# A change to a kernel

A Trainium2 kernel in raw Bass. Each change is traced through the code before it is run; then its result is given, and at the end why.

## The inputs

From the reference program:

~~~python
D_MODEL = 1024
BATCH = 1
SEQ = 128
DEPTH = 2
DEC_BATCH = 1
DEC_SEQ = 512
PAST_LEN = 128
GRID_W = 64
N_MIXERS = 2
N_DA = (DEPTH + 1) // 2
N_ML = DEPTH // 2
DA_HEADS = 8
DA_DK = 64
DA_DV = 2 * DA_DK
DA_QK = DA_HEADS * 2 * DA_DK
DA_V = DA_HEADS * DA_DV
ML_HEADS = 4
ML_DK = D_MODEL // 2 // ML_HEADS
ML_DV = D_MODEL // ML_HEADS
ML_QK = ML_HEADS * ML_DK
ML_V = ML_HEADS * ML_DV
ML_GATES = 2 * 2 * ML_HEADS
ML_IN = 2 * ML_QK + 2 * ML_V + ML_GATES
ML_CHUNK = 64
CONV_W = 3
D_FF = 2816
Q_BLOCK = 128
ROPE_THETA = 10000.0
ALPHA = (2 * DEPTH) ** 0.25
BETA = (8 * DEPTH) ** -0.25
EPS = 1e-5
kernel_name = 'hybrid_diffattn_mlstm_dit_step'
~~~

The reference program's inputs, by name, type and shape:

~~~text
x_prompt: float32 [1, 128, 1024]
x_sample: float32 [1, 512, 1024]
c: float32 [1, 1024]
cache_k: float32 [1, 1, 128, 8, 2, 64]
cache_v: float32 [1, 1, 128, 8, 128]
state_C: float32 [1, 1, 2, 4, 128, 256]
state_n: float32 [1, 1, 2, 4, 128]
state_m: float32 [1, 1, 2, 4]
c_ctx: float32 [1024]
ada_w: float32 [2, 1024, 6144]
ada_b: float32 [2, 6144]
ln_g: float32 [2, 2, 1024]
ln_b: float32 [2, 2, 1024]
da_w_qkv: float32 [1, 1024, 3072]
da_lam: float32 [1, 4, 64]
da_subln: float32 [1, 128]
da_w_o: float32 [1, 1024, 1024]
ml_w_in: float32 [1, 1024, 3088]
ml_conv_w: float32 [1, 3, 1024]
ml_conv_b: float32 [1, 1024]
ml_b_gate: float32 [1, 16]
ml_norm_w: float32 [1, 4, 256]
ml_w_out: float32 [1, 1024, 1024]
ffn_w_up: float32 [2, 1024, 5632]
ffn_conv_w: float32 [2, 3, 5632]
ffn_conv_b: float32 [2, 5632]
ffn_w_down: float32 [2, 2816, 1024]
~~~

## The kernel

This version passes the check below. Parts that the changes do not touch are left out, as marked.

~~~python
import math
from contextlib import ExitStack
import numpy as np
import concourse.bass as bass
from concourse import mybir
F32 = mybir.dt.float32
F32R = mybir.dt.float32r
ALU = mybir.AluOpType
ACT = mybir.ActivationFunctionType
AX = mybir.AxisListType
P = 128
D = 1024
KT = D // P
# ... lines 14 to 19 left out
GH = DFF // P // 2
# ... lines 21 to 24 left out
DEPTH = 2
ALPHA = (2 * DEPTH) ** 0.25
EPS = 1e-5
LAM_INIT = 0.8 - 0.6 * math.exp(-0.3 * 0)
QSCALE = DK ** -0.5
KSCALE = MDK ** -0.5
NMOD = 6 * KT
NB = 10
# ... lines 33 to 39 stand in the diff
V_FCW = V_LNB + DEPTH * 2 * KT
V_FCB = V_FCW + DEPTH * 2 * 3 * 2 * GH
V_MCW = V_FCB + DEPTH * 2 * 2 * GH
V_MCB = V_MCW + 3 * KT
V_SUB = V_MCB + KT
# ... lines 45 to 50 left out
NV = V_COND + 2 * KT
# ... lines 52 to 108 left out
ML_ORDER = [at for _, at in sorted((_ml_unit(what, h), 6 * h + c) for h in range(ML_HEADS)
                                   for c, what in enumerate(("q", "k", "v0", "v1", "o0", "o1")))]
GCOL = ((0, 4), (32, 12), (64, 0), (96, 8))
def hybrid_step(nc, a, o):
    ctx = ExitStack()
    with ctx:
        def sb(name, shape, dt=F32, scope=ctx):
            return scope.enter_context(nc.sbuf_tensor(name, shape, dt))
        def ps(name, shape, scope=ctx):
            return scope.enter_context(nc.psum_tensor(name, shape, F32))
        def sem(name):
            return ctx.enter_context(nc.semaphore(name))
# ... lines 121 to 126 left out
        vec = sb("vec", [P, NV])
        ident = sb("ident", [P, P])
        ones = sb("ones", [P, P])
        mean_w = sb("mean_w", [P, P])
        cond = sb("cond", [P, KT, 2])
        mods = sb("mods", [P, DEPTH * NMOD, 2])
# ... lines 133 to 135 left out
        xb = sb("xb", [P, KT])
        nst = sb("nst", [P, 2, ML_HEADS])
        mst = sb("mst", [P, 1])
        sx = sb("sx", [P, TP + 2])
        ss = sb("ss", [P, TP])
# ... lines 141 to 147 stand in the diff
            fus = [sb(f"fus{k}", [P, TP + 2], F32, s) for k in range(2)]
            fcv = [sb(f"fcv{k}", [P, TP], F32, s) for k in range(2)]
            fsg = sb("fsg", [P, TP], F32, s)
            fpr = sb("fpr", [P, TP], F32, s)
            sqj = [sb(f"sqj{k}", [P, TP], F32, s) for k in range(2)]
            with ExitStack() as g:
# ... lines 154 to 165 stand in the diff
            Qh = [sb(f"Qh{k}", [P, TP], F32R, s) for k in range(2)]
            Ql = [sb(f"Ql{k}", [P, TP], F32R, s) for k in range(2)]
            KW = TP - 2 + PAST
            Kh = [sb(f"Kh{k}", [P, KW], F32R, s) for k in range(2)]
            Kl = [sb(f"Kl{k}", [P, KW], F32R, s) for k in range(2)]
# ... lines 171 to 221 left out
        pj = [ps(f"pj{k}", [P, 2, 512]) for k in range(1)]
        with ExitStack() as s:
            pj.append(ps("pj1", [P, 2, 512], s))
            st_mu = ps("st_mu", [P, 2, 512], s)
# ... lines 226 to 238 stand in the diff
            psO = ps("psO", [P, 512], s)
        with ExitStack() as s:
            mS = ps("mS", [P, 2, 512], s)
            mT = ps("mT", [P, 2, 512], s)
            mO = ps("mO", [P, 2, 512], s)
        vec_in, const_in, perm_in, rope_in, ckv_in = (
            sem(n) for n in ("vec_in", "const_in", "perm_in", "rope_in", "ckv_in"))
        w_landed = [sem(f"w_landed{k}") for k in range(2)]
        w_hi, w_lo = sem("w_hi"), sem("w_lo")
        tile_done = sem("tile_done")
        pj_copied = sem("pj_copied")
        pj_added = sem("pj_added")
        aw_landed = [sem(f"aw_landed{k}") for k in range(AS)]
        xin = [sem(f"xin{j}") for j in range(KT)]
        fw_landed = [sem(f"fw_landed{k}") for k in range(FS)]
        fw_used, frow_copied, frow_turned = sem("fw_used"), sem("frow_copied"), sem("frow_turned")
        mods_ready = sem("mods_ready")
        mur_ready, side_ready = sem("mur_ready"), sem("side_ready")
# ... lines 257 to 263 stand in the diff
            sem(n) for n in ("sx_ready", "mu_done", "musq_ready", "sq_ready", "ss_ready", "va_done", "var_ready", "rstd_ready",
                             "rstd_psum", "xn_ready"))
        conv_ready, silu_ready, prod_ready, g_hi, g_ready = (
            sem(n) for n in ("conv_ready", "silu_ready", "prod_ready", "g_hi", "g_ready"))
        out_done, y_ready = sem("out_done"), sem("y_ready")
        lam_prod, lam_exp = sem("lam_prod"), sem("lam_exp")
        sc_done, nmax_ready, exp_ready, att_ready = (sem(n) for n in ("sc_done", "nmax_ready", "exp_ready", "att_ready"))
        t_full, t_free = sem("t_full"), sem("t_free")
        at_hi = sem("at_hi")
        roped, qk_hi, qk_ready, v_hi = (sem(n) for n in ("roped", "qk_hi", "qk_ready", "v_hi"))
        kv_out = [sem("k_out"), sem("v_out")]
        ck_split, sc_part = sem("ck_split"), sem("sc_part")
        ckc_hi = sem("ckc_hi")
        o_full, o_free, osq_ready, onorm, rms_ready = (
            sem(n) for n in ("o_full", "o_free", "osq_ready", "onorm", "rms_ready"))
        (wg_in, wg_clear, tri_in, wgh_ready, wg_ready, g_done, g_copied, ax_ready, ln_ready, lf_ready, a_ready, gm_ready, gx_ready,
         gq_ready, ab_ready, mt_full, mt_free, ms_done, ma_ready, mk_ready, me_ready, mat_hi, mo_full, mo_free,
         msq_ready, mrstd, mconv, msilu, mq_hi, ml_split, mc_hi, c0_in, c0_split, mv_full, mv_hi, mv_lo, c_out, mout_done, sig_ready) = (
            sem(n) for n in (
# ... lines 283 to 286 left out
        block = ctx.enter_context(nc.Block())
        def U(v):
            return v // 2, v % 2
        def loop(eng, n, body):
            with eng.Fori(0, n) as i:
                body(i)
        @block.sync
        def _(sp):
            sp.dma_start(vec[:, :], a["vecs"]).then_inc(vec_in, 16)
            sp.dma_start(ident[:, :], a["mats"][:, 0]).then_inc(const_in, 16)
# ... lines 297 to 300 left out
            def load_ada(units):
                for u in units:
                    if u >= AS:
                        sp.wait_ge(aw_used, u - AS + 1)
                    sp.dma_start(awr[u % AS][:, :, :].rearrange("p a n -> p (a n)"), a["w_ada"][u]).then_inc(aw_landed[u % AS], 16)
            def load_block(n, first=False):
                for k in range(FS):
                    if not first:
                        sp.wait_ge(fw_used, 4 * n + k - 3)
                    sp.dma_start(fwr[k][:, :, :].rearrange("p a n -> p (a n)"), a["w_ada"][bass.ds(4 * NB + 4 * n + k, 1)].rearrange(
                        "a p n -> p (a n)")).then_inc(fw_landed[k], 16)
            def load_qkv(v):
                load(a["w_qkv"][v], v // 2, v % 2, D, first=v < 2)
            def load_run(w, base, n, width, at=0):
                def body(i):
                    load_pair(w, base, i, width, at)
                loop(sp, n // 2, body)
            def load_pair(w, base, i, width, at):
                for k in range(2):
                    load(w[bass.ds(2 * i + k + at, 1)].rearrange("a p n -> p (a n)"), base // 2 + i, k, width)
# ... lines 321 to 334 left out
            load_ada(range(39, 4 * NB))
            load_qkv(5)
            load_run(a["w_qkv"], 6, 3 * DA_HEADS - 6, D, at=6)
            load_run(a["w_wo"], U_WO, KT, D)
            def load_ffn(layer, base):
                for half in range(2):
                    b = base + half * (2 * GH + KT)
                    at = (2 * layer + half) * 2 * GH
                    if layer:
                        load_run(a["w_up"], b, 2 * GH, D, at=at)
                    else:
                        for i in range(3):
                            load_pair(a["w_up"], b, i, D, at)
                        if half == 0:
                            sp.wait_ge(tile_done, b + 3)
                        load_block(7 * half, first=half == 0)
                        with sp.Fori(3, 9) as i:
                            load_pair(a["w_up"], b, i, D, at)
                            load_block(i + (7 * half - 2))
                        for i in range(9, GH):
                            load_pair(a["w_up"], b, i, D, at)
                    load_run(a["w_dn"], b + 2 * GH, KT, WMAX, at=(2 * layer + half) * KT)
# ... lines 357 to 359 left out
            for v, at in enumerate(ML_ORDER):
                load(a["w_mlin"][at], (U_MLIN + v) // 2, v % 2, D)
# ... lines 362 to 373 left out
        @block.gpsimd
        def _(pool):
            nc.gpsimd.memset(ones[:, :], 1.0)
            nc.gpsimd.memset(mean_w[:, :], 1.0 / D).then_inc(ones_ready, 1)
            def split_run(base, n, width):
                def body(i):
                    for k in range(2):
                        pool.wait_ge(w_hi, base + 2 * i + k + 1)
                        nc.gpsimd.tensor_tensor(wlo[k][:, 0:width], wraw[k][:, 0:width],
                                                whi[k][:, 0:width].bitcast(F32), ALU.subtract).then_inc(w_lo, 1)
                loop(pool, n // 2, body)
            def split_ffn(base, n, first):
                b = base + 2 * GH + KT
                for j in range(KT):
                    if j == 0:
                        pool.wait_ge(w_hi, base + first + 1)
                        nc.gpsimd.tensor_tensor(wnl[:, :], wraw[0][:, 0:D], wnh[:, :].bitcast(F32), ALU.subtract).then_inc(w_lo, 1)
                    else:
                        split_one(base + first + j, D)
                    residual(j)
                split_run(base + first + KT, 2 * GH - first - KT, D)
                split_run(base + 2 * GH, KT, WMAX)
                split_run(b, 2 * GH, D)
                out_split(b + 2 * GH, n, WMAX, 0)
            def output_lo(src, h_inst):
                def body(j):
                    pool.wait_ge(h_hi, KT * h_inst + j + 1)
                    lo, x, hi = (t[:, bass.ds(j, 1), :].rearrange("p a t -> p (a t)") for t in (Hl, src, Hh))
                    nc.gpsimd.tensor_tensor(lo, x, hi.bitcast(F32), ALU.subtract).then_inc(o_ready, 1)
                loop(pool, KT, body)
            def out_split(base, n, width, first):
                for i in range(first, KT):
                    k = i % 2
                    pool.wait_ge(w_hi, base + i + 1)
# ... lines 408 to 413 left out
            def add_square(n, j):
                pool.wait_ge(sq_ready, KT * n + j + 1)
                if j == 1:
                    if n:
                        pool.wait_ge(va_done, n)
                    nc.gpsimd.tensor_tensor(ss[:, :], sqj[0][:, :], sqj[1][:, :], ALU.add).then_inc(ss_ready, 1)
                else:
                    pool.wait_ge(ss_ready, ADDS * n + j - 1)
                    nc.gpsimd.tensor_tensor(ss[:, :], ss[:, :], sqj[j % 2][:, :], ALU.add).then_inc(ss_ready, 1)
# ... lines 423 to 426 left out
            def residual(j):
                nc.gpsimd.tensor_scalar(X[:, j, :], X[:, j, :], xa[:, j:j + 1], xb[:, j:j + 1], ALU.mult,
                                        ALU.add).then_inc(x_ready, 1)
# ... lines 430 to 463 left out
        @block.tensor
        def _(pe):
            mm = nc.tensor.matmul
            def tile(pair, k, ks, n_k=KT, src=None, pairs=1, read=None, spare=None):
# ... lines 468 to 476 left out
                for j in ks:
                    wh, wl = (w[:, j * P:(j + 1) * P] for w in spare or (whi[k], wlo[k]))
                    for n, (w, x) in enumerate(((wh, hi), (wh, lo), (wl, hi))):
                        for c in range(2):
                            last = mm(out[:, c, 0:HALF], w, x[:, j, c * HALF:(c + 1) * HALF],
                                      start=(j == 0 and n == 0), stop=(j == n_k - 1 and n == 2))
                if ks[-1] == n_k - 1:
                    last.then_inc(tile_done, 1)
            FULL = range(KT)
            def first_pair(pair, n_k, ready, base, src=None, reads=((), ())):
                for j in range(n_k):
# ... lines 488 to 520 stand in the diff
                if n:
                    pe.wait_ge(rstd_psum, n)
                for c in range(2):
                    mm(st_mu[:, c, 0:HALF], mean_w[:, :], sx[:, c * HALF:(c + 1) * HALF], start=True, stop=False)
                pe.wait_ge(ss_ready, ADDS * (n + 1))
                for c in range(2):
                    mm(st_va[:, c, 0:HALF], mean_w[:, :], ss[:, c * HALF:(c + 1) * HALF], start=True, stop=False)
                pe.wait_ge(pj_added, 2 + KT * (RUNS[n] + 1))
                for c in range(2):
                    last = mm(st_mu[:, c, 0:HALF], mean_w[:, :], X[:, LAST, c * HALF:(c + 1) * HALF], start=False, stop=True)
                last.then_inc(mu_done, 1)
                pe.wait_ge(sq_ready, KT * (n + 1))
                for c in range(2):
                    last = mm(st_va[:, c, 0:HALF], mean_w[:, :], sqj[LAST % 2][:, c * HALF:(c + 1) * HALF], start=False, stop=True)
                last.then_inc(va_done, 1)
            def ffn(layer, base, h_inst):
                for half in range(2):
                    b = base + half * (2 * GH + KT)
                    def up(i, spare=None):
                        for k in range(2):
                            tile(b // 2 + i, k, FULL, pairs=2, read=(pj_copied, copied + 2 * i + k - 1), spare=None if k else spare)
                    copied, added = 3 * DA_HEADS + (2 * layer + half) * 2 * GH + layer * 6 * ML_HEADS, KT * (1 + 2 * layer + half + layer)
                    pe.wait_ge(pj_added, added + 2)
                    if half == 0:
                        first_pair(b // 2, KT, h_ready, KT * h_inst)
                        up(1, (wnh, wnl))
                    else:
                        up(0)
                        up(1)
                    if layer:
# ... lines 551 to 566 stand in the diff
                            tile((b + 2 * GH) // 2 + i, k, range(GH), GH, (Gh, Gl), pairs=2, read=(pj_added, added + 2 * i + k + 1))
                    d = (b + 2 * GH) // 2
                    for k, js in ((0, range(GH - 1)), (1, range(4)), (0, (GH - 1,)), (1, range(4, GH))):
                        for j in js:
                            pe.wait_ge(g_ready, GH * (2 * layer + half) + j + 1)
                            tile(d, k, [j], GH, (Gh, Gl), pairs=2, read=(pj_copied, copied + 2 * GH - 1 + k))
# ... lines 573 to 588 stand in the diff
                idx, par, i = 5 * h + st, h % 2, QT[st]
                if idx > 0:
                    pe.wait_ge(exp_ready, idx)
                if idx == 1:
                    pe.wait_ge(mods_ready, 1)
# ... lines 594 to 600 left out
                for at, k0, k1, m in spans:
                    r = slice(DK * m, DK * (m + 1))
                    if i < 4 and at == 640:
                        pe.wait_ge(sc_part, 4 * h + i + 1)
                    for n, (q, kk) in enumerate(((Qh, Kh), (Qh, Kl), (Ql, Kh))):
                        last = mm(psS[:, at:at + k1 - k0], q[par][r, q0:q0 + P], kk[par][r, k0:k1],
                                  start=(n == 0), stop=(n == 2))
                    if i < 4 and at == 512:
# ... lines 609 to 613 left out
            def turn(h, st):
# ... lines 615 to 617 left out
                for c in range(1 if st == 0 else 5):
                    last = nc.tensor.transpose(psT[:, :, :].rearrange("p a b -> p (a b)")[:, c * P:(c + 1) * P],
                                               pr[idx % 2][:, 0, c * P:(c + 1) * P], ident[:, :])
                last.then_inc(t_full, 1)
            def swap(which, n):
# ... lines 623 to 625 left out
                mm(psT[:, 0, :], perm[:, :], src[:, L0:L0 + LAT], start=True, stop=True).then_inc(t_full, 1)
            def values_ctx(h):
# ... lines 628 to 631 left out
                for n, (v_, t_) in enumerate(((Vh, Aph), (Vh, Apl), (Vl, Aph))):
                    last = mm(psO[:, 0:CTX], v_[par][:, 5, :], t_[:, :], start=(n == 0), stop=(n == 2))
                last.then_inc(o_full, 1)
            def values_lat(h):
# ... lines 636 to 638 left out
                for c in range(5):
                    for n, (v_, t_) in enumerate(((Vh, Ah), (Vh, Al), (Vl, Ah))):
                        last = mm(psO[:, :], v_[par][:, c, :], t_[:, c, :], start=(c == 0 and n == 0),
                                  stop=(c == 4 and n == 2))
                last.then_inc(o_full, 1)
            def rms(h):
                pe.wait_ge(osq_ready, h + 1)
                t_wait(USE["r", h])
                for c in range(2):
                    last = mm(psT[:, c, 0:HALF], ones[:, :], ss[:, c * HALF:(c + 1) * HALF], start=True, stop=True)
                last.then_inc(t_full, 1)
            def turn_v(h):
                pe.wait_ge(pj_copied, 3 * h + 3)
                t_wait(USE["v", h])
                for c in range(5):
                    col = L0 + c * P if c < 4 else C0
                    last = nc.tensor.transpose(psT[:, :, :].rearrange("p a b -> p (a b)")[:, c * P:(c + 1) * P],
                                               v32[:, col:col + P], ident[:, :])
# ... lines 657 to 711 left out
                    qkv(q2, [4, 5, 6])
            first_pair(0, KT, h_ready, 0, reads=((), ()))
            ada_block(4)
            pe.wait_ge(perm_in, 16)
            swap("q", 0)
# ... lines 717 to 737 stand in the diff
            values_lat(DA_HEADS - 1)
            rms(DA_HEADS - 1)
            def project_out(base, n, copied, added):
                pe.wait_ge(pj_copied, copied)
                first_pair(base // 2, KT, o_ready, KT * n, reads=[(pj_added, added + k + 1) for k in range(2)])
                project_rest(base, added)
            def project_rest(base, added):
                with pe.Fori(1, KT // 2) as i:
                    for k in range(2):
                        tile(base // 2 + i, k, FULL, pairs=2, read=(pj_added, added + 2 * i + k + 1))
# ... lines 748 to 763 left out
            def gates(j):
                for n, (x, w) in enumerate(((Hh, wgh), (Hl, wgh), (Hh, wgl))):
                    for c in range(2):
                        last = mm(mS[0:GROWS, c, 0:HALF], w[:, j, :], x[:, j, c * HALF:(c + 1) * HALF],
                                  start=(j == 0 and n == 0), stop=(j == KT - 1 and n == 2))
                return last
            def rows(h, d):
# ... lines 771 to 773 left out
                pick_h = ident[r, 32 * d + h:32 * d + h + 1].to_broadcast([ML_HEADS, P])
                mm(flatT[:, 0:LAT], pick_h, Ar[r, L0:L0 + LAT], start=True, stop=True)
                mm(flatT[:, LAT:LAT + P], pick_h, Ar[r, C0:C0 + CTX], start=True, stop=True).then_inc(mt_full, 1)
            def gate_tables():
                pe.wait_ge(gx_ready, 1)
                m_wait(("g", 0))
                for q, t in enumerate((3, 4, 5)):
                    for i in range(5):
                        c = L0 + i * P if i < 4 else C0
                        at = 64 * (5 * q + i)
                        nc.tensor.transpose(flatT[:, at:at + GR], gr[t][:, c:c + P], ident[0:GR, 0:GR])
                nc.tensor.transpose(flatT[:, 64 * G_WS:64 * G_WS + GR], gr[1][:, C0:C0 + CTX], ident[0:GR, 0:GR]).then_inc(mt_full, 1)
            def m_scores(h, st):
# ... lines 787 to 793 left out
                for bank, (k0, k1) in enumerate(spans):
                    for n, (q, kk) in enumerate(((mQh, mKh), (mQh, mKl), (mQl, mKh))):
                        last = mm(mS[:, bank, 0:k1 - k0], q[:, q0:q0 + P], kk[:, k0:k1], start=(n == 0), stop=(n == 2))
                last.then_inc(ms_done, 1)
            def m_turn(h, st):
                pe.wait_ge(ma_ready, 5 * h + st + 1)
                m_wait(("t", 5 * h + st))
                for c in range(1 if st == 0 else 6):
                    last = nc.tensor.transpose(flatT[:, c * P:(c + 1) * P], mA[:, c * P:(c + 1) * P], ident[:, :])
                last.then_inc(mt_full, 1)
            def m_turn_v(h, w):
# ... lines 805 to 810 left out
                for c in range(5):
                    col = L0 + c * P if c < 4 else C0
                    last = nc.tensor.transpose(flatO[:, c * P:(c + 1) * P], v[:, col:col + P], ident[:, :])
                last.then_inc(mv_full, 1)
            def m_turn_k(h):
                m_wait(("k", h))
                nc.tensor.transpose(flatT[:, 0:P], h32[1][:, C0:C0 + CTX], ident[:, :]).then_inc(mt_full, 1)
            def m_values(h, part):
# ... lines 819 to 825 left out
                for w in range(2):
# ... lines 827 to 832 left out
                    for c, (vh, vl, th, tl) in enumerate(terms):
                        for n, (v_, t_) in enumerate(((vh, th), (vh, tl), (vl, th))):
                            last = mm(mO[:, w, 0:P if part == 0 else 2 * P], v_, t_, start=(c == 0 and n == 0),
                                      stop=(c == len(terms) - 1 and n == 2))
                last.then_inc(mo_full, 1)
            def m_states(h):
                pe.wait_ge(mt_free, MUSE["k", h] + 1)
                m_wait(("n", h))
                for d in range(2):
                    last = mm(mT[:, d, 0:MDV + 2], kw[:, d, :], vc[:, :], start=True, stop=True)
                last.then_inc(mt_full, 1)
            def m_mean(h):
                pe.wait_ge(mo_free, 3 * h + 3)
                m_wait(("c", h))
                for c in range(2):
                    for w in range(2):
                        last = mm(mT[:, c, 0:HALF], ones[:, :], hO[:, w, c * HALF:(c + 1) * HALF], start=(w == 0), stop=(w == 1))
                last.then_inc(mt_full, 1)
            def m_square_sum(h):
                pe.wait_ge(msq_ready, h + 1)
                m_wait(("s", h))
                for c in range(2):
                    for w, sq in enumerate((ss[:, c * HALF:(c + 1) * HALF], rs[:, c, :])):
                        last = mm(mT[:, c, 0:HALF], ones[:, :], sq, start=(w == 0), stop=(w == 1))
# ... lines 857 to 946 left out
        @block.scalar
        def _(act):
# ... lines 949 to 958 left out
            def h_build(inst, n):
                for j in range(KT):
# ... lines 961 to 963 left out
                    for t0, t1, m in SPANS:
                        fn(h32[j % 2][:, t0:t1], X[:, j, t0:t1], ACT.Identity, scale=la[:, j, m:m + 1], bias=lb[:, j, m:m + 1])
# ... lines 966 to 982 left out
            def acc_tiles(base, n, width, last_width):
                for j in range(KT):
                    if j < KT - 2:
                        split(base // 2 + j // 2 + 1, j % 2, width)
                    elif last_width:
                        split(base // 2 + KT // 2, j % 2, last_width)
                    square(n, j)
            def out_tiles(base, width=D, last_width=D):
                def body(i):
                    for k in range(2):
                        split(base // 2 + i + 1, k, width)
                loop(act, KT // 2 - 1, body)
                if last_width:
                    for k in range(2):
                        split(base // 2 + KT // 2, k, last_width)
            def ffn(layer, base, last=False):
                for half in range(2):
                    b = base + half * (2 * GH + KT)
                    cnt = (2 * layer + half) * GH
                    def body(i, width=D):
                        if half == 0 and isinstance(i, int) and i == 0:
                            act.wait_ge(w_landed[0], 16 * (b // 2 + 2))
                            nc.scalar.copy(wnh[:, :], wraw[0][:, 0:D]).then_inc(w_hi, 1)
                        if not isinstance(i, int) or cnt + i > 0:
                            act.wait_ge(conv_ready, 2 * cnt + 2 * i)
                        evac(b // 2 + i, 0, fus[0][:, 1:TP + 1], pairs=2)
                        if half or not isinstance(i, int) or i > 0:
                            split(b // 2 + i + 1, 0, width)
                        evac(b // 2 + i, 1, fus[1][:, 1:TP + 1], pairs=2)
                        split(b // 2 + i + 1, 1, width)
                        act.wait_ge(conv_ready, 2 * cnt + 2 * i + 1)
                        fn(fsg[:, :], fcv[0][:, :], ACT.Silu).then_inc(silu_ready, 1)
                        act.wait_ge(prod_ready, cnt + i + 1)
                        g = Gh[:, bass.ds(i, 1), :].rearrange("p a t -> p (a t)") if not isinstance(i, int) else Gh[:, i, :]
                        nc.scalar.copy(g, fpr[:, :]).then_inc(g_hi, 1)
                    body(0)
                    with act.Fori(1, GH - 1) as i:
# ... lines 1020 to 1027 left out
            fn(cond[:, :, :].rearrange("p a b -> p (a b)"), vec[:, V_COND:V_COND + 2 * KT], ACT.Silu).then_inc(cond_ready, 1)
# ... lines 1029 to 1196 left out
            def m_exps(h, st):
# ... lines 1198 to 1203 left out
                for d in range(2):
                    bias = gq[:, G_MAX + i, d, h:h + 1]
                    at = 0 if i == 4 else i * P
# ... lines 1207 to 1210 left out
                    last = fn(mW[:, d, at:at + P], am[:, d, i * P:(i + 1) * P], ACT.Exp, bias=bias)
# ... lines 1212 to 1223 left out
            def m_out(h, part):
# ... lines 1225 to 1227 left out
                at, w = (C0, P) if part == 0 else (L0 + (part - 1) * 2 * P, 2 * P)
                nc.scalar.copy(hO[:, :, at:at + w], mO[:, :, 0:w]).then_inc(mo_free, 1)
# ... lines 1230 to 1237 left out
            def m_k_hi(h):
                n0 = vec[:, V_N0:V_N0 + 2 * ML_HEADS].rearrange("p (d h) -> p d h", d=2)[:, :, h]
# ... lines 1240 to 1381 left out
                    act.wait_ge(xn_ready, KT * 3 + j + 1)
                fn(X[:, j, :], X[:, j, :], ACT.Identity, scale=xa[:, j:j + 1], bias=xb[:, j:j + 1]).then_inc(y_ready, 1)
        @block.vector
        def _(dve):
# ... lines 1386 to 1405 stand in the diff
            def mod(layer, which):
                at = layer * NMOD + which * KT
                return mods[:, at:at + KT, :]
            def coefficients(ln, shift=None, scale=None):
                at = (2 * ln[0] + ln[1]) * KT
                g, b = vec[:, V_LNG + at:V_LNG + at + KT], vec[:, V_LNB + at:V_LNB + at + KT]
# ... lines 1412 to 1418 left out
                ts(la[:, :, :], scale, 1.0, None, ALU.add)
                dve.drain()
                tt(lb[:, :, :], la[:, :, :], b[:, :, None].to_broadcast([P, KT, 2]), ALU.mult)
                dve.drain()
                tt(lb[:, :, :], lb[:, :, :], shift, ALU.add)
                tt(la[:, :, :], la[:, :, :], g[:, :, None].to_broadcast([P, KT, 2]), ALU.mult)
# ... lines 1425 to 1429 left out
            def gated(base, gate, acc):
# ... lines 1431 to 1435 left out
                def tile(j, k):
                    dve.wait_ge(tile_done, base + j + 1)
                    for bank, c0, c1, at, m in PIECES:
                        x = X[:, bass.ds(j, 1), at:at + c1 - c0].rearrange("p a t -> p (a t)")
                        gt = mods[:, bass.ds(gate + j, 1), m]
                        last = stt(out=x, in0=pj[k][:, bank, c0:c1], scalar=gt, in1=x, op0=ALU.mult, op1=ALU.add)
                    last.then_inc(pj_added, 1)
                if not acc:
                    def body(i):
                        for k in range(2):
                            tile(2 * i + k, k)
                        dve.drain()
                    loop(dve, KT // 2, body)
                    return
                for j in range(KT):
                    tile(j, j % 2)
                    if j < LAST:
                        dve.drain()
                        tt(sx[:, 0:TP], sx[:, 0:TP], X[:, j, :], ALU.add).then_inc(sx_ready, 1)
                        dve.drain()
            def layer_norm(n):
# ... lines 1457 to 1459 left out
                stt(out=sx2, in0=rs[:, :, :], scalar=-1.0, in1=st_va[:, :, 0:HALF], op0=ALU.mult, op1=ALU.add)
                dve.drain()
                ts(sx[:, 0:TP], sx[:, 0:TP], 0.0, EPS, ALU.max, ALU.add).then_inc(var_ready, 1)
# ... lines 1463 to 1472 left out
            def ffn(layer, base):
# ... lines 1474 to 1477 left out
                for half in range(2):
                    b = base + half * (2 * GH + KT)
                    cnt = (2 * layer + half) * GH
                    w0 = V_FCW + (2 * layer + half) * 3 * 2 * GH
                    b0 = V_FCB + (2 * layer + half) * 2 * GH
                    copied = 3 * DA_HEADS + layer * 6 * ML_HEADS + 2 * cnt
                    def body(i):
                        for k in range(2):
                            f, c = fus[k], fcv[k]
                            dve.wait_ge(pj_copied, copied + 2 * i + k + 1)
                            tap = [col(w0 + 2 * GH * t + 2 * i + k) for t in range(3)]
                            ts(c[:, :], f[:, 1:TP + 1], tap[1], col(b0 + 2 * i + k), ALU.mult, ALU.add)
                            dve.drain()
                            stt(out=c[:, :], in0=f[:, 0:TP], scalar=tap[0], in1=c[:, :], op0=ALU.mult, op1=ALU.add)
                            dve.drain()
                            stt(out=c[:, :], in0=f[:, 2:TP + 2], scalar=tap[2], in1=c[:, :], op0=ALU.mult,
                                op1=ALU.add).then_inc(conv_ready, 1)
                        dve.drain()
                        dve.wait_ge(silu_ready, cnt + i + 1)
                        tt(fpr[:, :], fsg[:, :], fcv[1][:, :], ALU.mult).then_inc(prod_ready, 1)
                        dve.drain()
                        dve.wait_ge(g_hi, cnt + i + 1)
                        gh, gl = (g[:, bass.ds(i, 1), :].rearrange("p a t -> p (a t)") for g in (Gh, Gl))
                        tt(gl, fpr[:, :], gh.bitcast(F32), ALU.subtract).then_inc(g_ready, 1)
                    if layer:
# ... lines 1503 to 1517 stand in the diff
                        if layer == 0:
                            coefficients((0, 1), mod(1, 0), mod(1, 1))
                        else:
                            coefficients((1, 1))
                    gated(b + 2 * GH, layer * NMOD + 5 * KT, half == 1)
# ... lines 1523 to 1541 stand in the diff
                build_lo(j)
            dve.wait_ge(vec_in, 16)
            lv = vec[:, V_LAM:V_LAM + 4 * DK].rearrange("p (a b) -> p a b", a=4)
            tt(lamp[:, :, :], lv[:, 0:4:2, :], lv[:, 1:4:2, :], ALU.mult)
            dve.drain()
            nc.vector.tensor_reduce(lam[:, 0:2], lamp[:, :, :], AX.X, ALU.add).then_inc(lam_prod, 1)
            ts(lam[:, 6:7], vec[:, V_SUB:V_SUB + 1], 1.0 - LAM_INIT, None, ALU.mult)
            dve.wait_ge(lam_exp, 1)
            stt(out=lam[:, 4:5], in0=lam[:, 3:4], scalar=-LAM_INIT, in1=lam[:, 2:3], op0=ALU.add, op1=ALU.subtract)
# ... lines 1551 to 1558 left out
            def combine(h, st):
# ... lines 1560 to 1568 left out
                stt(out=p_[:, 0, 0:w], in0=p_[:, 1, 0:w], scalar=sm[:, 8:9], in1=p_[:, 0, 0:w], op0=ALU.mult,
                    op1=ALU.add).then_inc(att_ready, 1)
# ... lines 1571 to 1578 left out
            def rotate(which, n):
# ... lines 1580 to 1585 left out
                tt(x, x, sx[:, 0:LAT], ALU.add).then_inc(roped, 1)
# ... lines 1587 to 1608 left out
            def head(h):
# ... lines 1610 to 1630 left out
                    rotate("k", h + 1)
                combine(h, 3)
                nmax(h, 4)
                turned(h, 3)
                if nxt:
# ... lines 1636 to 1652 stand in the diff
                head(h)
            combine(DA_HEADS - 1, 4)
            turned(DA_HEADS - 1, 4)
            normalise(DA_HEADS - 1)
            coefficients((0, 0), mod(0, 3), mod(0, 4))
# ... lines 1658 to 1663 left out
            def gate_columns():
# ... lines 1665 to 1668 left out
                for r, c in GCOL:
                    stt(out=gtmp[r:r + 4, :], in0=vec[r:r + 4, V_BG + c:V_BG + c + 4], scalar=1.0, in1=ident[r:r + 4, r:r + 4],
                        op0=ALU.mult, op1=ALU.mult, accum_out=gbias[r:r + 4, :])
                dve.drain()
                for d in range(2):
                    r, c = 32 * d, V_M0 + ML_HEADS * d
                    stt(out=gtmp[r:r + 4, :], in0=vec[r:r + 4, c:c + 4], scalar=1.0, in1=ident[r:r + 4, r:r + 4],
# ... lines 1676 to 1692 left out
            ts(mKh[:, TP - 2:TP - 2 + P], ident[:, :], 1.0, None, ALU.mult)
            ts(mKl[:, TP - 2:TP - 2 + P], ident[:, :], 0.0, None, ALU.mult)
# ... lines 1695 to 1699 left out
            def gate_rows():
# ... lines 1701 to 1710 left out
                for span in (lat, ctx_):
                    scan(b[:, span], ones_.to_broadcast([GR, span.stop - span.start]), gr[0][:, span], 0.0, ALU.mult, ALU.add)
                dve.drain()
                for span, rev in ((lat, lat_rev), (ctx_, ctx_rev)):
                    scan(O32m[back, 2, rev], ones[back, 0:1].to_broadcast([4, span.stop - span.start]), O32m[back, 0, rev], 0.0,
                         ALU.mult, ALU.add)
# ... lines 1717 to 1729 left out
                tt(gr[5], mx, b, ALU.add)
                for d, c in ((0, C0 + CTX - 1), (1, C0)):
                    r = slice(32 * d, 32 * d + 4)
                    ts(gnb[r, :], O32m[r, 3, c:c + 1], -1.0, math.log(KSCALE), ALU.mult, ALU.add)
                    last = tt(mst[r, :], O32m[r, 3, c:c + 1], O32m[r, 2, c:c + 1], ALU.add)
# ... lines 1735 to 1743 left out
            def m_mask(h, d):
# ... lines 1745 to 1748 left out
                tt(am[:, d, :].rearrange("p (i k) -> p i k", i=5), t, trm[:, d, None, :].to_broadcast([P, 5, P]),
                   ALU.add).then_inc(mt_free, 1)
            def m_combine(h, st):
# ... lines 1752 to 1763 left out
                if i < 4:
                    tt(mdn[:, 0:2], mdn[:, 0:2], mdn[:, 2:4], ALU.add)
# ... lines 1766 to 1785 left out
                stt(out=mA[:, d0:d0 + P], in0=mW[:, 1, d0:d0 + P], scalar=mdn[:, 7:8], in1=mA[:, d0:d0 + P], op0=ALU.mult,
                    op1=ALU.add).then_inc(ma_ready, 1)
# ... lines 1788 to 1796 left out
            def m_conv(h, w):
# ... lines 1798 to 1804 left out
                ts(c[:, :], sx[:, 1:TP + 1], tap[1], col(V_MCB + 4 * w + h), ALU.mult, ALU.add)
                dve.drain()
                stt(out=c[:, :], in0=sx[:, 0:TP], scalar=tap[0], in1=c[:, :], op0=ALU.mult, op1=ALU.add)
                dve.drain()
                stt(out=c[:, :], in0=sx[:, 2:TP + 2], scalar=tap[2], in1=c[:, :], op0=ALU.mult,
                    op1=ALU.add).then_inc(mconv, 1)
# ... lines 1811 to 1813 left out
            def m_k_lo(h):
                n0 = vec[:, V_N0:V_N0 + 2 * ML_HEADS].rearrange("p (d h) -> p d h", d=2)[:, :, h]
# ... lines 1816 to 1830 left out
            def m_centre(h):
                dve.wait_ge(mt_full, MUSE["c", h] + 1)
                for w in range(2):
                    x = hO[:, w, :].rearrange("p (a b) -> p a b", a=2)
                    last = stt(out=x, in0=mT[:, :, 0:HALF], scalar=-1.0 / MDV, in1=x, op0=ALU.mult, op1=ALU.add)
# ... lines 1836 to 1924 left out
def _layout(x):
# ... lines 1926 to 1931 left out
    pick = lambda v, h: cols(v)[:, order[h]]
    fcw, fcb = x["ffn_conv_w"], x["ffn_conv_b"]
    rows = lambda v: np.broadcast_to(v.reshape(1, -1), (P, v.size))
    vec = [cols(x["ada_b"])] + [cols(x["ln_g"]), cols(x["ln_b"])]
# ... lines 1936 to 1978 left out
~~~

## The check

Each version is built for the chip and then run in the instruction-level simulator with its race detector on. The run must end, and the outputs must be finite and agree with the reference within bounds. A version can fail by a data race, a semaphore race, a deadlock, NaN or inf, wrong values, a read of memory that it has not written, or a refusal by the build. The simulator fills memory that was never written with NaN and refuses most reads of bytes that still belong to an earlier tile.

## Change 1, to the kernel above

~~~diff
--- before.py
+++ after.py
@@ -33,7 +33,8 @@
 NF = DEPTH * NMOD // 4 - NB
 AS = 11
 FS = 4
-ROWS = 98
+RUN = 7
+PAD = 30
 V_ADAB = 0
 V_LNG = V_ADAB + DEPTH * NMOD
 V_LNB = V_LNG + DEPTH * 2 * KT
@@ -141,7 +142,7 @@
         rs = sb("rs", [P, 2, HALF])
         h32t = sb("h32t", [P, 2, TP])
         h32 = [h32t[:, k, :] for k in range(2)]
-        pick = sb("pick", [P, 2])
+        pick = sb("pick", [P, 2 * RUN])
         with ExitStack() as s:
             Gh = sb("Gh", [P, GH, TP], F32R, s)
             Gl = sb("Gl", [P, GH, TP], F32R, s)
@@ -154,12 +155,14 @@
                 wnh = sb("wnh", [P, D], F32R, g)
                 wnl = sb("wnl", [P, D], F32R, g)
             fwr = [sb(f"fwr{k}", [P, 2, 512], F32, s) for k in range(FS)]
-            frow = sb("frow", [ROWS, 512], F32, s)
+            frow = sb("frow", [P, 512], F32, s)
+            condf = sb("condf", [P, KT, PAD + 32], F32, s)
         with ExitStack() as s:
             awr = [sb(f"awr{k}", [P, 2, 512], F32, s) for k in range(5)]
             behind = sb("behind", [P, 9448], F32, s)
             awr += [sb(f"awr{k}", [P, 2, 512], F32, s) for k in range(5, AS)]
-            arow = [sb(f"arow{k}", [ROWS, 512], F32, s) for k in range(2)]
+            arow = sb("arow", [P, 512], F32, s)
+            conda = sb("conda", [P, KT, PAD + 32], F32, s)
         with ExitStack() as s:
             O32 = sb("O32", [P, KT, TP], F32, s)
             v32 = sb("v32", [P, TP], F32, s)
@@ -226,13 +229,12 @@
             st_va = ps("st_va", [P, 2, 512], s)
         with ExitStack() as s:
             pspare = ps("pspare", [P, 2, 512], s)
-            pmod = ps("pmod", [P, 4 * NB, 2], s)
-            pspare1 = ps("pspare1", [P, 512], s)
-            prow = [ps(f"prow{k}", [ROWS, 512], s) for k in range(2)]
+            pmod = [ps(f"pmod{k}", [P, 4, 2 * RUN], s) for k in range(2)][::-1]
+            prow = [ps(f"prow{k}", [P, 512], s) for k in range(2)]
         with ExitStack() as s:
             pspare2 = ps("pspare2", [P, 2, 512], s)
-            pfrow = ps("pfrow", [ROWS, 512], s)
-            pfmod = ps("pfmod", [P, 4 * NF, 2], s)
+            pfrow = ps("pfrow", [P, 512], s)
+            pfmod = ps("pfmod", [P, 4, 2 * RUN], s)
         with ExitStack() as s:
             psS = ps("psS", [P, 3 * 512], s)
             psT = ps("psT", [P, 2, 512], s)
@@ -257,7 +259,7 @@
         coef_ready, x_scaled = sem("coef_ready"), sem("x_scaled")
         aw_used = sem("aw_used")
         row_copied, row_turned = sem("row_copied"), sem("row_turned")
-        cond_ready, rows_clear, ones_ready = sem("cond_ready"), sem("rows_clear"), sem("ones_ready")
+        cond_ready, cond_padded, ones_ready = sem("cond_ready"), sem("cond_padded"), sem("ones_ready")
         h32_ready, h_hi, h_ready = sem("h32_ready"), sem("h_hi"), sem("h_ready")
         o_ready, x_ready = sem("o_ready"), sem("x_ready")
         sx_ready, mu_done, musq_ready, sq_ready, ss_ready, va_done, var_ready, rstd_ready, rstd_psum, xn_ready = (
@@ -488,33 +490,30 @@
                     pe.wait_ge(ready, base + j + 1)
                     for k in range(2):
                         tile(pair, k, [j], n_k, src, pairs=2, read=reads[k])
-            def ada_block(n):
-                if n > 1:
-                    pe.wait_ge(row_copied, n - 1)
+            def block(b, n, out, conds, bufs, landed, used, at):
                 for kp in range(4):
-                    u = 4 * n + kp
-                    pe.wait_ge(aw_landed[u % AS], 16 * (u // AS + 1))
+                    u = at + kp
+                    pe.wait_ge(landed[u % len(bufs)], 16 * (u // len(bufs) + 1))
                     for r in range(2):
                         g = 32 * ((2 * kp + r) % 4)
-                        last = mm(prow[n % 2][g:g + 2, :], cond[:, 2 * kp + r, :], awr[u % AS][:, r, :], start=(kp < 2), stop=(kp >= 2))
-                    last.then_inc(aw_used, 1)
-            def ada_turn(n):
-                pe.wait_ge(row_copied, n + 1)
+                        last = mm(out[g:g + 32, :], conds[:, 2 * kp + r, PAD - 2 * b:PAD - 2 * b + 32], bufs[u % len(bufs)][:, r, :],
+                                  start=(b == 0 and kp < 2), stop=(b == n - 1 and kp >= 2))
+                    last.then_inc(used, 1)
+            def ada_block(n):
+                k = 0 if n < 4 else 1
+                block(n - 4 * k, 6 if k else 4, prow[k], conda, awr, aw_landed, aw_used, 4 * n)
+            def ada_turn(k):
+                pe.wait_ge(row_copied, k + 1)
+                w = 12 if k else 8
                 for q in range(4):
-                    last = mm(pmod[:, 4 * n + q, :], arow[n % 2][:, q * P:(q + 1) * P], pick[0:ROWS, :], start=True, stop=True)
+                    last = mm(pmod[k][:, q, 0:w], arow[:, q * P:(q + 1) * P], pick[:, 0:w], start=True, stop=True)
                 last.then_inc(row_turned, 1)
             def ffn_block(n):
-                for kp in range(4):
-                    pe.wait_ge(fw_landed[kp], 16 * (n + 1))
-                    for r in range(2):
-                        g = 32 * ((2 * kp + r) % 4)
-                        last = mm(pfrow[g:g + 2, :], cond[:, 2 * kp + r, :], fwr[kp][:, r, :], start=(kp < 2), stop=(kp >= 2))
-                    last.then_inc(fw_used, 1)
-            def ffn_turn(n):
-                pe.wait_ge(frow_copied, n + 1)
+                block(n % RUN, RUN, pfrow, condf, fwr, fw_landed, fw_used, 4 * n)
+            def ffn_turn(half):
+                pe.wait_ge(frow_copied, half + 1)
                 for q in range(4):
-                    last = mm(pfmod[:, bass.ds(4 * n + q, 1), :].rearrange("p a b -> p (a b)"), frow[:, q * P:(q + 1) * P], pick[0:ROWS, :],
-                              start=True, stop=True)
+                    last = mm(pfmod[:, q, :], frow[:, q * P:(q + 1) * P], pick[:, :], start=True, stop=True)
                 last.then_inc(frow_turned, 1)
             def layer_norm_stats(n):
                 pe.wait_ge(sx_ready, LAST * (n + 1))
@@ -551,16 +550,13 @@
                         with pe.Fori(2, GH) as i:
                             up(i)
                     else:
-                        up(2)
                         if half == 0:
-                            pe.wait_ge(rows_clear, 2)
-                        ffn_block(7 * half)
-                        with pe.Fori(3, 9) as i:
+                            pe.wait_ge(cond_padded, 2)
+                        for i in range(2, 2 + RUN):
                             up(i)
-                            ffn_turn(i + (7 * half - 3))
-                            ffn_block(i + (7 * half - 2))
+                            ffn_block(RUN * half + i - 2)
                         up(9)
-                        ffn_turn(7 * half + 6)
+                        ffn_turn(half)
                         up(10)
                     def down(i):
                         for k in range(2):
@@ -573,16 +569,10 @@
                     with pe.Fori(1, KT // 2) as i:
                         down(i)
             pe.wait_ge(ones_ready, 1)
-            pe.wait_ge(cond_ready, 1)
-            pe.wait_ge(rows_clear, 1)
-            ada_block(0)
-            ada_block(1)
+            pe.wait_ge(cond_padded, 1)
+            for n in range(4):
+                ada_block(n)
             ada_turn(0)
-            ada_block(2)
-            ada_turn(1)
-            ada_block(3)
-            ada_turn(2)
-            ada_turn(3)
             def qkv(v, ks):
                 tile(v // 2, v % 2, ks)
             def scores(h, st):
@@ -717,21 +707,16 @@
             swap("k", 0)
             qkv(2, [0, 1, 2, 3])
             ada_block(5)
-            ada_turn(4)
             qkv(2, [4, 5, 6, 7])
             ada_block(6)
-            ada_turn(5)
             qkv(3, [0, 1])
             ada_block(7)
-            ada_turn(6)
             qkv(3, [2, 3])
             ada_block(8)
-            ada_turn(7)
             qkv(3, [4, 5])
             ada_block(9)
-            ada_turn(8)
             qkv(3, [6])
-            ada_turn(9)
+            ada_turn(1)
             for h in range(DA_HEADS):
                 head(h)
             turn(DA_HEADS - 1, 4)
@@ -1386,20 +1371,27 @@
             tt, ts, stt = nc.vector.tensor_tensor, nc.vector.tensor_scalar, nc.vector.scalar_tensor_tensor
             def col(i, n=1):
                 return vec[:, bass.ds(i, n)] if not isinstance(i, int) else vec[:, i:i + n]
-            def add_bias(pm, t0, t1, base=0):
-                b = vec[:, V_ADAB + t0:V_ADAB + t1]
-                last = tt(mods[:, t0:t1, :], pm[:, t0 - base:t1 - base, :], b[:, :, None].to_broadcast([P, t1 - t0, 2]), ALU.add)
-                if t1 == 4 * NB:
+            def add_bias(pm, t0, n):
+                pm4 = pm[:, :, 0:2 * n].rearrange("p q (b m) -> p b q m", m=2)
+                m4 = mods[:, t0:t0 + 4 * n, :].rearrange("p (b q) m -> p b q m", q=4)
+                b4 = vec[:, V_ADAB + t0:V_ADAB + t0 + 4 * n].rearrange("p (b q) -> p b q", q=4)
+                last = tt(m4, pm4, b4[:, :, :, None].to_broadcast([P, n, 4, 2]), ALU.add)
+                if t0 == 16:
                     last.then_inc(mods_ready, 1)
                 dve.drain()
-            def copy_rows(n):
-                dve.wait_ge(aw_used, 4 * (n + 1))
-                if n > 1:
-                    dve.wait_ge(row_turned, n - 1)
-                nc.vector.tensor_copy(arow[n % 2][:, :], prow[n % 2][:, :]).then_inc(row_copied, 1)
-            def copy_block(n):
-                dve.wait_ge(fw_used, 4 * n + 4)
+            def copy_rows(k):
+                dve.wait_ge(aw_used, 4 * NB if k else 16)
+                if k:
+                    dve.wait_ge(row_turned, 1)
+                nc.vector.tensor_copy(arow[:, :], prow[k][:, :]).then_inc(row_copied, 1)
+            def copy_block(half):
+                dve.wait_ge(fw_used, 4 * RUN * (half + 1))
                 nc.vector.tensor_copy(frow[:, :], pfrow[:, :]).then_inc(frow_copied, 1)
+            def pad_cond(t):
+                nc.vector.memset(t[:, :, :], 0.0)
+                dve.drain()
+                dve.wait_ge(cond_ready, 1)
+                nc.vector.tensor_copy(t[:, :, PAD:PAD + 2], cond[:, :, :]).then_inc(cond_padded, 1)
             def build_lo(j):
                 dve.wait_ge(h_hi, j + 1)
                 tt(Hl[:, j, :], h32[j % 2][:, :], Hh[:, j, :].bitcast(F32), ALU.subtract).then_inc(h_ready, 1)
@@ -1503,15 +1495,13 @@
                         loop(dve, GH, body)
                     else:
                         if half == 0:
-                            nc.vector.memset(pfrow[:, :], 0.0).then_inc(rows_clear, 1)
-                        loop(dve, 2, body)
-                        with dve.Fori(2, 9) as i:
-                            body(i)
-                            copy_block(i + (7 * half - 2))
+                            pad_cond(condf)
+                        loop(dve, 9, body)
+                        copy_block(half)
                         with dve.Fori(9, GH) as i:
                             body(i)
-                        dve.wait_ge(frow_turned, 7 * half + 7)
-                        add_bias(pfmod, 4 * (NB + 7 * half), 4 * (NB + 7 * half + 7), 4 * NB)
+                        dve.wait_ge(frow_turned, half + 1)
+                        add_bias(pfmod, 4 * (NB + RUN * half), RUN)
                     if half == 0:
                         dve.wait_ge(x_ready, KT * (2 * layer + 1))
                     if half:
@@ -1523,19 +1513,16 @@
             nc.vector.memset(xa[:, :], 0.0).then_inc(pj_added, 1)
             nc.vector.memset(xb[:, :], 0.0).then_inc(pj_added, 1)
             dve.wait_ge(const_in, 16)
-            tt(pick[:, :], ident[:, 0:2], ident[:, 32:34], ALU.add)
-            for k in range(2):
-                nc.vector.memset(prow[k][:, :], 0.0)
-            dve.drain()
-            tt(pick[:, :], pick[:, :], ident[:, 64:66], ALU.add)
-            dve.drain()
-            tt(pick[:, :], pick[:, :], ident[:, 96:98], ALU.add).then_inc(rows_clear, 1)
+            pad_cond(conda)
+            tt(pick[:, :], ident[:, 0:2 * RUN], ident[:, 32:32 + 2 * RUN], ALU.add)
+            for g in (64, 96):
+                dve.drain()
+                tt(pick[:, :], pick[:, :], ident[:, g:g + 2 * RUN], ALU.add)
             for k in range(2):
                 clear_pads(h32[k])
-            for n in range(4):
-                copy_rows(n)
-            dve.wait_ge(row_turned, 4)
-            add_bias(pmod, 0, 2 * KT)
+            copy_rows(0)
+            dve.wait_ge(row_turned, 1)
+            add_bias(pmod[0], 0, 4)
             ts(la[:, :, :], mod(0, 1), 1.0, None, ALU.add)
             ts(lb[:, :, :], mod(0, 0), 1.0, None, ALU.mult).then_inc(coef_ready, 1)
             for j in range(KT):
@@ -1636,17 +1623,14 @@
                     k_lo(h + 1)
                 if prev:
                     normalise(h - 1)
-            copy_rows(4)
             dve.wait_ge(rope_in, 16)
             rotate("q", 0)
             q_lo(0)
             rotate("k", 0)
-            copy_rows(5)
             k_lo(0)
-            for n in range(6, NB):
-                copy_rows(n)
-            dve.wait_ge(row_turned, NB)
-            add_bias(pmod, 2 * KT, 4 * NB)
+            copy_rows(1)
+            dve.wait_ge(row_turned, 2)
+            add_bias(pmod[1], 2 * KT, 6)
             for j in range(KT):
                 clear_pads(O32[:, j, :])
             for h in range(DA_HEADS):
~~~

### Trace

1. Hunks in order.
- Constants: `ROWS` goes, `RUN = 7` and `PAD = 30` arrive.
- `pick` grows from 2 to 14 columns.
- SBUF: `frow` gets 128 partitions, `condf` [P,8,62] is added, and `arow` becomes one buffer beside `conda` [P,8,62].
- PSUM: `pmod` becomes two tensors in reversed order, `pspare1` goes, and `prow`, `pfrow`, `pfmod` change shape.
- Semaphore `rows_clear` becomes `cond_padded`.
- PE: a shared `block` accumulates many blocks into one row tile; the turns become one per run; the FFN loop is unrolled.
- DVE: `add_bias`, `copy_rows`, `copy_block`, `pad_cond` and their call sites.

2. Does the padded slice put each block in its own rows? `conds[:, 2 * kp + r, PAD - 2 * b:PAD - 2 * b + 32]`: b=0 gives 30:62, b=3 gives 24:56, b=6 gives 18:50, all inside 62. The condition sits at columns 30 and 31, so it is slice column 2b, 2b+1 and lands on rows g+2b, g+2b+1. Every other column is zero and adds zero. The rows are right.

3. Do the start flags keep the partial sums? g runs 0, 32 (kp 0), 64, 96 (kp 1), 0, 32 (kp 2), 64, 96 (kp 3). `start=(b == 0 and kp < 2)` opens each quadrant once, and later blocks accumulate. The Trainium skill on PSUM says the zero region is one bank by the quadrants written, so one quadrant's start leaves the other three alone. M=32 fills a quadrant exactly, so all 128 rows are written and the removed memset of `prow` and `pfrow` is not missed. `stop` comes at b=n-1, kp>=2, once per quadrant.

4. Turn and bias. `pick` is the sum of identity columns 0:14, 32:46, 64:78, 96:110, so it sums rows p with p%32==c: the four quadrant partials for c = 2b+m. The product of `arow[:, q*P:(q+1)*P]` and `pick[:, 0:w]` has w=8 for four blocks, 12 for six, 14 for seven. `add_bias` reads `"p q (b m) -> p b q m"` and writes mods t0+4b+q, the old index 4n+q. Ranges: 0..15, 16..39, 40..67, 68..95, in all 96 = DEPTH*NMOD. `if t0 == 16` fires once. The operands have three free dimensions, one input in PSUM and one in SBUF, which suits VectorE. The values agree.

5. Who orders `pick` for PE, now that its signal is gone? The last `tt(pick...)` comes before `copy_rows(0)` on DVE, whose completion increments `row_copied`; `ada_turn(0)` waits for that. DVE is a strict FIFO, and the kernel already relies on this with `la` ahead of the `lb` instruction carrying `coef_ready`. Drains stand between the in-place additions. Closed.

6. `conda`: memset, drain, wait `cond_ready`, copy, increment. ACT raises `cond_ready` from `vec`, with nothing needed from DVE there. PE waits `cond_padded` 1, which also implies the condition is ready. `condf` brings it to 2, and PE waits 2 before `ffn_block(0)`. One engine increments the semaphore, so neither wait can be met by a stray increment.

7. ADA counts. The first run does blocks 0-3, u=0..15, with thresholds 16*(u//11+1); u=11 reuses buffer 0 at 32. sp refills after `aw_used` >= 1, which PE reaches alone. `copy_rows(0)` waits 16, the second waits 40, after `row_turned` 1 frees `arow`. Blocks 4-9 go to `prow[1]` with b=0..5 and n=6. `ada_turn(1)` waits `row_copied` 2, which DVE gives after `k_lo(0)`; the two swaps it needs were issued earlier on PE. No cycle.

8. Banks. With whole-bank allocation, `pspare` holds 2-3, the new `pmod` tensors 4 and 5, `prow` 6 and 7; `[::-1]` puts `pmod[0]` in 5 and `pmod[1]` in 4. Does `swap`, writing psT bank 5, meet the reader of `pmod[0]`? The `add_bias(pmod[0])` read precedes `coef_ready`, hence `h_ready`, which `first_pair(0...)` awaits before the swaps. Closed. `pmod[1]` in bank 4 meets psS: later scores wait `mods_ready` at idx 1, and idx 0's spans are left out, though its bank 4 relation to the second bias addition is as it was. `prow[1]` in bank 7 is done before `psO` is used.

9. FFN trips, half 0. PE does up(2), block 0, up(3), block 1, ..., up(8), block 6, up(9), turn. sp loads pair i then block i-2, in the same order; thresholds for block 6 are 16*7, and refill k=3 needs `fw_used` 24, reached by block 5. DVE runs bodies 0-8, then waits 28. Could up(9) hang on DVE stuck in `copy_block(0)`? It needs tile 18 copied; ACT's evac needs `conv_ready` 2*cnt+18, given by body 8. Block 6 needs nothing later. It moves on.

10. Half 1. Block 7 has b=0 and restarts `pfrow`; PE already passed `frow_copied` 1 in `ffn_turn(0)`, so the copy has finished. `copy_block(1)` waits 56 and overwrites `frow` after DVE saw `frow_turned` 1. `ffn_turn(1)` rewrites `pfmod` after `frow_copied` 2, which follows the first `add_bias` on DVE. Against st_mu in banks 4-5, the increment of `cond_padded` to 2 stands where that of `rows_clear` stood on DVE, after the layer norm. Closed.

11. SBUF. The ADA tail shrinks: arow plus conda is 2048+1984 = 4032 bytes, against 4096. Both end their use by `ada_turn(1)`, PE's place of the old last turn. `condf` adds 1984 bytes behind `frow`, growing the FFN scope; the total cannot be formed. What overlays those bytes in the attention and mLSTM scopes stands in left-out lines. The printed order has DVE write `condf` after attention and its projection, and PE last read it in block 13, before DVE's wait for `frow_turned` 2. No conflict is printed, only an unseen remainder, such as an early load into that place.

12. Weighing: counts, indices, flags and banks all hold. The riskiest new access is the start at block 7 over `pfrow`, closed by `pe.wait_ge(frow_copied, half + 1)`; the remaining doubt is the address of `condf`. The forecast is that the version passes.

Verdict before the run: it passes the check (chance of passing: 80 in 100).

### Result

The version passed the check. It also gave the right result on a Trainium2 chip.

## Why change 1 passed

A near version failed with a data race:

~~~text
PsumBankConflict: PSUM bank conflict (core 0): PE WRITE(psT) and the earlier DVE READ(pmod1) both use PSUM bank 5, partitions 0-31, and nothing orders them: the earlier instruction is DVE instruction #41 and engine PE is only synchronized with DVE instructions through #40.
Prior Instruction I-12415 : DVE TensorTensor wait:S[row_turned]>=2 out=[dt.float32@mods_set+32:[[192, 128], [1, 48]]] in=[dt.float32@pmod1_set:[[56, 128], [2, 6], [14, 4], [1, 2]], dt.float32@vec_set+16:[[857, 128], [1, 24], [0, 2]]] op=AluOpType.add  update:S[mods_ready]++1
[cut]
~~~

From that version to this one:

~~~diff
--- before.py
+++ after.py
@@ -230,5 +230,5 @@
         with ExitStack() as s:
             pspare = ps("pspare", [P, 2, 512], s)
-            pmod = [ps(f"pmod{k}", [P, 4, 2 * RUN], s) for k in range(2)]
+            pmod = [ps(f"pmod{k}", [P, 4, 2 * RUN], s) for k in range(2)][::-1]
             prow = [ps(f"prow{k}", [P, 512], s) for k in range(2)]
         with ExitStack() as s:
~~~

The tight place is PSUM reuse between the modulation turns and attention. By the printed shapes, and if one tensor takes whole banks, `pspare` sits on banks 2-3, the two `pmod` tensors on 4 and 5, and `prow` on 6 and 7. Over them lie `psS` (2-4), `psT` (5-6) and `psO` (7).

The near version put the second run in `pmod1`, bank 5. Its DVE read, the TensorTensor waiting `S[row_turned]>=2`, is `add_bias(pmod[1], 2 * KT, 6)`. PE wrote `psT` in bank 5 while synchronized only through DVE instruction #40, and that read is #41. The message as printed does not name the writing instruction.

`[::-1]` makes `pmod[1]` the bank 4 tensor. Bank 4 is the third bank of `psS`, and `if idx == 1:` `pe.wait_ge(mods_ready, 1)` precedes the later scores. The idx 0 spans are left out, but `turn` handles one 128-column block at st 0, so they likely stay out of bank 4.

The first run moves to bank 5. Its read precedes `coef_ready`, on which the h build and thus `first_pair(0, KT, h_ready, 0, ...)` depend, ahead of the swaps into `psT`. The rule, that two engines on one bank and quadrant must be ordered, comes from the message and the Trainium skill's PSUM page.

The trace in hindsight. The forecast was right. Step 8 decided it: it placed `pmod[1]` in bank 4 and `pmod[0]` in bank 5 and found an order for each.

Step 9 is false at "ACT's evac needs `conv_ready` 2*cnt+18, given by body 8". up(9) waits for at most 18 copies, which end with pair 8, and that evac waits for 2*cnt+16, given by body 7; 18 belongs to pair 9. The finding of no cycle stands.

Step 8 left the idx 0 spans open, step 10 placed the layer norm by left-out lines, and step 11 left the SBUF total and what overlays `condf` open. The passing run settles these for the checker.

To carry over. When PSUM scratch tensors are split or reordered over banks that a later phase reuses, find for each bank the last read by another engine and the wait that the next writer of that bank makes after it. Two tensors of equal shape are not interchangeable when only one of the banks has such a wait.
